# A change to a kernel

A Trainium2 kernel in raw Bass. Each change is traced through the code before it is run; then its result is given, and at the end why.

## The inputs

From the reference program:

~~~python
D_MODEL = 2048
BATCH = 1
SEQ = 256
DEPTH = 1
N_DN_HEADS = 8
DN_HEAD_DIM = 128
DN_WIDTH = N_DN_HEADS * DN_HEAD_DIM
N_FOURIER_GROUPS = 8
FOURIER_GROUP_DIM = 128
FOURIER_WIDTH = N_FOURIER_GROUPS * FOURIER_GROUP_DIM
CONV_WIDTH = 5
CHUNK = 64
D_FF = 4 * D_MODEL
N_BRANCHES = 2
EPS = 1e-6
SPLIT_SIZES = (DN_WIDTH, DN_WIDTH, DN_WIDTH, DN_WIDTH, FOURIER_WIDTH, 4 * N_DN_HEADS, N_BRANCHES * D_MODEL)
IN_WIDTH = int(sum(SPLIT_SIZES))
SPLIT_POINTS = tuple(int(s) for s in np.cumsum(SPLIT_SIZES)[:-1])
N_MEM = 256
BRANCH_W = 1024
N_BRANCH = 3
CHUNK_2 = 128
SG_GROUPS = 8
SG_GROUP_W = BRANCH_W // SG_GROUPS
SSM_GROUP_W = 16
SSM_GROUPS = BRANCH_W // SSM_GROUP_W
SSM_STATE = 64
XA_HEADS = 4
XA_HEAD_DIM = BRANCH_W // XA_HEADS
N_IN = 7 * BRANCH_W + N_BRANCH * D_MODEL
DT_MIN = 1e-3
DT_MAX = 1e-1
EIG_CLIP = 1e-4
_drawn_inputs = setup_inputs
def setup_inputs(seed=0):
    out = dict(first_inputs(seed))
    for name, value in second_inputs(seed + 1).items():
        if name != "x":
            out[name + "_2"] = value
    return out
def setup_inputs(seed=0):
    import zlib
    import numpy as np
    out = dict(_drawn_inputs(seed))
    spreads = {}
    factors = {'g_mix': 3.306,
     'g_dn_head': 6.559,
     'mem_norm_g_2': 8.0,
     'sg_ln_g_2': 30.955,
     'sg_ln_b_2': 200.0,
     'ssm_a_re_2': 64.0,
     'ssm_a_im_2': 24.024,
     'ssm_log_dt_2': 27.656,
     'ssm_b_re_2': 33.912,
     'ssm_b_im_2': 34.272,
     'ssm_c_re_2': 32.52,
     'ssm_c_im_2': 34.688,
     'glu_w_2': 25.193,
     'glu_b_2': 200.0,
     'g_mlp': 8.0,
     'sg_b_2': 5.139,
     'ssm_d_2': 3.3}
    for name, (base, spread) in spreads.items():
        noise = np.random.default_rng([zlib.crc32(name.encode()), seed]).standard_normal(out[name].shape)
        drawn = base * np.exp(spread * noise) if base else spread * noise
        out[name] = __import__('jax').numpy.asarray(drawn.astype(out[name].dtype))
    for name, factor in factors.items():
        out[name] = (out[name] * factor).astype(out[name].dtype)
    return out
~~~

## The kernel

This version passes the check below. Parts that the changes do not touch are left out, as marked.

~~~python
from contextlib import ExitStack
import numpy as np
import concourse.bass as bass
from concourse import mybir
F32 = mybir.dt.float32
F32R = mybir.dt.float32r
ALU = mybir.AluOpType
ACT = mybir.ActivationFunctionType
AX = mybir.AxisListType
P = 128
T = 256
NT = T // P
D = 2048
KD = D // P
W = 1024
KW = W // P
HD = 128
NW = 512
KU = 4
# ... lines 20 to 61 left out
CHUNKS = weight_chunks()
# ... lines 63 to 70 left out
def end(name, n):
    return FIRST[INDEX[(name, n)] + 1]
# ... lines 73 to 121 left out
def schedule():
    s = {}
    put_at = lambda place, *step: s.setdefault(place, []).append(step)
    put = lambda slot, *step: put_at(2 * slot + 1, *step)
    f = end("w_f", 1)
    for part in range(4):
# ... lines 128 to 142 left out
        at = end("w_v", half)
# ... lines 144 to 147 left out
    put(end("w_gate_a", 3) - 1, "load_z")
    for k in range(8):
        put(end("w_gate_a", 3) + 1 if k < 2 else end("w_fourier" if k < 6 else "w_dn_up", (k - 2) % 4) + 1,
            "load_gate", k)
    at = 2 * end("w_gate_a", 3) - 1
    for part, place in enumerate((0, 2, 4, 6)):
# ... lines 154 to 156 left out
    put(end("w_dn_up", 0), "load_x")
    for n in range(4):
        if n:
# ... lines 160 to 166 stand in the diff
            for part in range(4):
                put_at(at + 1 + part, "turn_rows", "mlp", n, part, 4)
            put_at(at + 5, "turn_gain", "mlp", n)
# ... lines 170 to 172 left out
        at = 2 * end(f"w_mlp_down{NPIECE - 1}", 0) + 3 + 8 * n
        for part in range(8):
            put_at(at + part, "turn_rows", "pre", n, part, 2)
# ... lines 176 to 187 stand in the diff
            put_at(2 * e + 9 + part, "mem_turn", t, part)
        for n in range(4):
            put_at(2 * e + 10 + 4 * n, "mem_stats", t, n)
# ... lines 191 to 193 left out
        put(e + 12, "mem_root", t)
    put(end("w_mlp_up", 3) + 20, "load_mem", 1)
    put(end("w_o", 3) + 1, "mlp_root")
# ... lines 197 to 205 left out
    put(a + 1, "final_root")
    for k in range(4):
        put(a + 11 + k, "final_scale", k)
# ... lines 209 to 216 stand in the diff
    a = end("w2_bx", 1) + 1
    put(a - 1, "load_u")
    put(a, "load_b")
    put(a, "ssm_u")
    for i in range(17):
        for part, place in enumerate((0, 2, 3, 5)):
            put_at(2 * (a + 3) + 1 + SSM_PLACES * i + place, "ssm", i, part)
    a += 3 + -(-SSM_PLACES * 17 // 2)
    for i, name in enumerate(("load_av", "load_ln_gb", "load_au", "load_ag")):
        put(a - 1 + i, name)
    put(a + 4, "load_km")
    for part in range(3):
        put_at(2 * a + 4 + 2 * part, "sg_norm", part)
# ... lines 230 to 241 stand in the diff
        put(a + 4 + 3 * h, "xa_score", h)
        put(a + 5 + 3 * h, "xa_prob", h)
        put(a + 6 + 3 * h, "xa_out", h)
    assert a + 16 < end("w2_gate2", 3)
    put(a + 16, "load_xg")
    for k in range(12):
        j, n = (0, 2, 1)[(k - 2) // 4], (k - 2) % 4
        put(end("w2_gate2", 3) + 1 if k < 2 else end(f"w_branch{j}", n) + 1, "load_gate2", k)
    put(end("glu_w", 1), "load_bg")
    put(end("w_branch1", 0), "load_post_g")
    put(end("w2_gate2", 3) - 3, "xa_gate")
    put(end("glu_w", 1), "glu_rest")
    put(end("glu_w", 1) + 2, "glu_gate")
    at = 2 * end("w2_gate2", 3) + 1
    for part in range(16):
        put_at(at + part, "turn_plain", "xo", part)
    put_at(at + 17, "plain_hi", "xo")
    put_at(at + 19, "plain_lo", "xo")
    at = 2 * end("w_branch0", 3) - 1
    for part in range(8):
# ... lines 262 to 270 left out
    def done(self, *names):
        self.count += 1
        for n in names:
            self.new[n] = (self.key, self.count)
        return 1
    def engine_of(self, name):
        return self.old[name][0] if self.old else "act"
    def at(self, *names):
        marks = [self.old[n] if self.old else ("act", 1) for n in names]
        assert len({key for key, _ in marks}) == 1, names
        return max(value for _, value in marks)
# ... lines 282 to 284 left out
KB = 1024
def build(nc, t_in, out, old, new):
    with ExitStack() as ctx:
        sem = lambda n: ctx.enter_context(nc.semaphore(n))
# ... lines 289 to 291 left out
        def at(name, off, shape, dt=F32):
            return nc.alloc_sbuf_tensor_at(name, shape, dt, offset=base + off)
# ... lines 294 to 305 left out
        b_hi, b_lo = [], []
# ... lines 307 to 309 left out
        b_raw = [at(f"b{i}_raw", bb + (16 * i + 8) * KB, [P, KW, T]) for i in range(2)]
# ... lines 311 to 357 left out
        y_rows = region("y_rows", 0, [P, NT, D])
# ... lines 359 to 381 left out
        av = region("av", 0, [P, NT, W])
# ... lines 383 to 386 left out
        km_rows = region("km_rows", 40, [P, NT, W])
        kmT = region("kmT", 0, [P, KW, T])
        vm = region("vm", 40, [P, NT, W])
        xq_rows = region("xq_rows", 8, [P, NT, W])
        xqT = region("xqT", 32, [P, KW, T])
# ... lines 392 to 395 left out
        glu = region("glu", 40, [P, NT, W])
        bg_rows = region("bg_rows", 48, [P, NT, W])
        acc = ctx.enter_context(nc.psum_tensor("acc", [P, 2, NT, NW], F32))
        banks = ctx.enter_context(nc.psum_tensor("banks", [P, 4, NW], F32))
        spilled = nc.dram_tensor("spilled", [len(SPILLS), NT, P, NW], F32).ap()
        act_done, dve_done, pool_done, pe_done = (sem(f"{e}_done") for e in ("act", "dve", "pool", "pe"))
        done = {"act": act_done, "dve": dve_done, "pool": pool_done, "pe": pe_done}
# ... lines 403 to 406 left out
        pe_used = sem("pe_used")
# ... lines 408 to 410 left out
        loaded = {n: sem(f"loaded_{n}") for n in (
            "x_0", "x_1", "x_2", "x_3", "small", "rest", "w_sc", "level", "dft", "z", "gate0", "gate1", "x2", "mem", "g_final", "c",
            "u", "b_in", "av", "au", "ag", "ln_gb", "w_sg", "km", "vm", "xq", "xg",
            "glu_b", "bg", "post_g")}
# ... lines 415 to 450 left out
        def wide_jobs(rows, dst, mode, gains=None, ts_=range(NT), kts=KD):
            return [(rows_src(rows, t, kt), dst(kt, t), mode, gains and wide(gains[:, kt:kt + 4], P))
# ... lines 453 to 456 left out
        A_FREE = {"heads": end("w_gate_a", 3), "mlp": end("w_dn_up", 3), "pre": end("w_mlp_up", 2 * NPIECE - 1)}
        JOBS = {
# ... lines 459 to 462 left out
            "y": wide_jobs(y_rows, b_dst, "plain"),
            "mlp": wide_jobs(x_rows, a_dst, "gain", cols["g_mlp"]),
            "merge": wide_jobs(y_rows, b_dst, "plain"),
        }
        mem_piece = lambda t, n: [x[:, 4 * n:4 * n + 4, t * P:(t + 1) * P] for x in (m_raw, m_hi, m_lo)]
        a_piece = lambda t, n: [x[:, 4 * n:4 * n + 4, t * P:(t + 1) * P] for x in (a_raw, a_hi, a_lo)]
        TURN_GAIN = {"mlp": cols["g_mlp"], "pre": pre_gain}
# ... lines 470 to 475 stand in the diff
            if name in ("w_o", "w_out"):
                return lambda k: (b_hi[k // KW][:, k % KW, :], b_lo[k // KW][:, k % KW, :])
            if name in ("w_fourier", "w_branch0"):
                return lambda k: (b_hi[0][:, k, :], b_lo[0][:, k, :])
            if name in ("glu_w",):
                return lambda k: (b_hi[1][:, k, :], b_lo[1][:, k, :])
            if name.startswith("w_mlp_down"):
                i = int(name[10:]) % 2
                return lambda k: (b_hi[i][:, k, :], b_lo[i][:, k, :])
            if name.startswith("xa_w"):
                return lambda k: (m_hi[:, k, :], m_lo[:, k, :])
            first = KW if name == "w_branch1" else 0
            return lambda k: (a_hi[:, first + k, :], a_lo[:, first + k, :])
# ... lines 489 to 504 left out
        def _(sp):
            me = Side("sp", sp, done, old, new)
            def weight(n):
                if n >= RAW:
                    sp.wait_ge(pe_used, n - RAW + 1)
                sp.dma_start(raw[:, n % RAW, :], t_in["w"][n]).then_inc(landed[n % RAW], 16)
            def load(dst, src, landing):
                sp.dma_start(dst, src).then_inc(landing, 16)
            def load_spilled(dst, matrix, n, landing):
                for t in range(NT):
                    k = (NT * SPILL_OF[INDEX[(matrix, n)]] + t) % RAW
                    sp.wait_ge(spill_stored[k], spills_until(matrix, n, t))
                sp.dma_start(dst, spill(matrix, n)).then_inc(landing, 16)
# ... lines 518 to 520 left out
            def load_z():
                sp.wait_ge(pe_done, me.at("scan1.3.out.PE"))
                sp.wait_ge(dve_done, me.at("scan1.3.out.DVE"))
                load_rows(z_rows[:, :, :, :].rearrange("p t h c -> p t (h c)"), "w_z", loaded["z"])
            def load_gate(k):
                m = "w_gate_f" if k < 4 else "w_gate_a"
                if k < 2:
                    for n in (2, 3):
                        for t in range(NT):
                            sp.wait_ge(spill_stored[(2 * n + t) % RAW], spills_until("w_gate_a", n, t))
                elif k < 6:
                    sp.wait_ge(dve_emptied, emptied(INDEX[("w_fourier", k - 2)], "dve"))
                else:
                    sp.wait_ge(dve_done, me.at(f"w_dn_up{k - 6}.y"))
                load_spilled(gate_in[:, k % 2], m, k % 4, loaded[f"gate{k % 2}"])
            def load_x():
                sp.wait_ge(act_done, me.at("heads.hi"))
                sp.wait_ge(dve_done, me.at("heads.lo"))
                load(x_rows[:, :, :], t_in["x"].rearrange("t p n -> p t n"), loaded["x2"])
# ... lines 540 to 545 stand in the diff
                load(mem_rows[:, :], t_in["mem"][t], loaded["mem"])
            def load_g_final():
                sp.wait_ge(pe_used, end(f"w_mlp_down{NPIECE - 2}", 3))
                load(gain[:, :], t_in["g_final"], loaded["g_final"])
            def load_c():
                sp.wait_ge(dve_done, me.at("pre.T"))
                load(c_in[:, 0], t_in["c_re"], loaded["c"])
                load(c_in[:, 1], t_in["c_im"], loaded["c"])
            def load_u():
                sp.wait_ge(dve_done, me.at("pre.T"))
                load_rows(u_rows, "w2_bx", loaded["u"])
            def load_b():
                for t in range(NT):
                    sp.wait_ge(spill_stored[2 + t], spills_until("xa_wk", 1, t))
                load(b_in[:, :, :, :], t_in["b_in"], loaded["b_in"])
            def load_av():
                sp.wait_ge(pe_done, me.at("ssm16.y"))
                sp.wait_ge(dve_done, me.at("ssm15.DVE"))
                sp.wait_ge(pool_done, me.at("ssm15.POOL"))
                load_rows(av, "w2_av", loaded["av"])
                load(w_sg[:, :, :], t_in["w_sg"], loaded["w_sg"])
# ... lines 567 to 573 stand in the diff
                load_rows(xq_rows, "w2_xq", loaded["xq"])
            def load_xg():
                sp.wait_ge(act_done, me.at("xa3.out"))
                sp.wait_ge(pe_done, me.at("xa3.score"))
                load_rows(xg_rows, "w2_xg", loaded["xg"])
                load(glu_b[:, :], t_in["glu_b"], loaded["glu_b"])
            def load_gate2(k):
                j, n = (0, 2, 1)[k // 4], k % 4
                if k < 2:
                    for c in (2, 3):
                        for t in range(NT):
                            sp.wait_ge(spill_stored[(2 * c + t) % RAW], spills_until("w2_gate2", c, t))
                elif k < 6:
                    sp.wait_ge(dve_emptied, emptied(INDEX[("w_branch0", k - 2)], "dve"))
                else:
                    sp.wait_ge(dve_done, me.at(f"w_branch{(0, 2, 1)[(k - 2) // 4]}{(k - 2) % 4}.y"))
                load_spilled(gate_in[:, k % 2], f"w2_gate{j}", n, loaded[f"gate{k % 2}"])
            def load_bg():
                sp.wait_ge(pe_done, me.at("gelu_rows.T"))
                load_rows(bg_rows, "w2_bg", loaded["bg"])
            def load_post_g():
                sp.wait_ge(dve_done, me.at("glu.T"))
                load(post_gain[:, :], t_in["post_g"], loaded["post_g"])
            def store(i):
                k = SPILL_OF[i]
                for t in range(NT):
                    sp.wait_ge(act_emptied, emptied(i, "act") - NT + t + 1)
                    b = (NT * k + t) % RAW
                    src = stage_b if CHUNKS[i][0].startswith("xa_w") else stage
                    sp.dma_start(spilled[k, t], src[:, b, :]).then_inc(spill_stored[b], 16)
# ... lines 604 to 636 left out
            for t, n0, n1 in FINAL_DVE:
                sp.wait_ge(dve_done, me.at(f"out{t}{n0}"))
                sp.dma_start(out[0, t * P:(t + 1) * P, n0 * NW:n1 * NW], y_rows[:, t, n0 * NW:n1 * NW])\
                    .then_inc(out_stored, 16)
            sp.wait_ge(out_stored, 16 * len(FINAL_DVE))
        @block.scalar
        def _(act):
# ... lines 644 to 646 left out
            def split(n):
                act.wait_ge(landed[n % RAW], 16 * (n // RAW + (n % RAW > 0)))
                if n >= HIGH:
                    act.wait_ge(pe_used, n - HIGH + 1)
                act.activation(w_hi[:, n % HIGH, :], raw[:, n % RAW, :], ACT.Copy)\
                   .then_inc(hi_split, 1)
            def quarter(n, k):
                c = slice(k * NW, (k + 1) * NW)
                act.wait_ge(landed[n] if n else quarter_landed[k], 16)
                act.activation(w_hi[:, n, c], raw[:, n, c], ACT.Copy).then_inc(early_hi, 1)
            def job(tag, j):
                src, dst, mode, g = JOBS[tag][j]
# ... lines 659 to 676 left out
            def mem_hi(t, n):
                turned_rows, hi, _ = mem_piece(t, n)
                act.wait_ge(dve_done, me.at(f"mem{t}.{n}.gain"))
                act.activation(hi, turned_rows, ACT.Copy).then_inc(act_done, me.done(f"mem{t}.{n}.hi", f"mem{t}.hi"))
            def turn_hi(tag, n):
                act.wait_ge(pe_used, A_FREE[tag])
# ... lines 683 to 687 left out
            def rows_in(tag, n):
                if tag in A_FREE:
                    act.wait_ge(pe_used, A_FREE[tag])
# ... lines 691 to 699 left out
            def heads_in(j):
                act.wait_ge(pe_used, A_FREE["heads"])
# ... lines 702 to 706 left out
            def empty(i):
# ... lines 708 to 710 left out
                act.wait_ge(pe_used, FIRST[i + 1])
# ... lines 712 to 719 left out
                for t in range(NT):
                    src, func = acc[:, i % 2, t, :], ACT.Copy
# ... lines 722 to 728 left out
                    elif name == "w_mlp_up":
                        dst, func = hidden[:, t, (n % 2) * NW:(n % 2 + 1) * NW], ACT.Relu
# ... lines 731 to 737 left out
                    act.activation(dst, src, func, scale=rms(norm, t)).then_inc(act_emptied, 1)
            def tables():
                act.wait_ge(loaded["rest"], 16)
                act.wait_ge(loaded["w_sc"], 16)
# ... lines 742 to 747 stand in the diff
                for q, t in halves():
                    at = (slice(None), slice(4 * q, 4 * q + 4), slice(t * P, (t + 1) * P))
                    act.activation(hi[at], raw_rows[at], ACT.Copy).then_inc(act_done, me.done(f"{tag}.hi"))
            def scalars(part):
                if part == 0:
                    act.wait_ge(pe_done, me.at("scT.proj"))
                    act.activation(scT[0:32, :], bank_of("scT", 0)[0:32, 0:T], ACT.Copy)\
# ... lines 755 to 810 left out
            def conv_back(half, x):
                for t in range(NT):
                    act.wait_ge(pe_done, me.at(f"v{half}.T{t}"))
                    for c in range(2):
                        rs = slice(64 * c, 64 * c + 64)
                        act.activation(v_mix[rs, (t + c) % 2], four(bank_of(f"v{half}", t)[rs, :]), ACT.Copy)\
                            .then_inc(act_done, me.done(f"v{half}.rows{t}"))
# ... lines 818 to 838 left out
            def ssm_small(part):
                T_ = lambda i: ssm_t[:, i, :]
                if part == 0:
                    act.wait_ge(pe_used, end(f"w_mlp_down{NPIECE - 1}", 3))
# ... lines 843 to 849 left out
            def ssm_u():
                for j in range(4):
                    t, q = j // 2, j % 2
                    act.wait_ge(pe_done, me.at(f"uT.{j}.T"))
                    act.activation(uT[:, 4 * q:4 * q + 4, t * P:(t + 1) * P], four(bank_of("uT", j)), ACT.Copy)\
# ... lines 855 to 861 left out
            def gelu_turn():
                act.wait_ge(act_done, me.here())
                act.wait_ge(pe_done, me.at("sg_mix.PE"))
# ... lines 865 to 872 stand in the diff
                    act.activation(dst[:, 4 * q:4 * q + 4, t * P:(t + 1) * P], four(bank_of(tag, j)), ACT.Copy,
                        scale=scale)\
                        .then_inc(act_done, me.done(f"{tag}.{j}.t"))
            def xa_score(h):
# ... lines 877 to 883 left out
            def xa_prob(h):
                act.wait_ge(pe_done, me.at(f"xa{h}.PT"))
                act.activation(flat(probT[:, :, :]), bank_of("xp", h), ACT.Copy)\
                    .then_inc(act_done, me.done(f"xa{h}.pT"))
            def xa_out(h):
                act.wait_ge(pe_done, me.at(f"xa{h}.O"))
                act.activation(flat(xqT[:, 2 * h:2 * h + 2, :]), bank_of("xo_", h), ACT.Copy)\
                    .then_inc(act_done, me.done(f"xa{h}.out"))
            def glu_rest():
                act.wait_ge(dve_emptied, emptied(INDEX[("glu_w", 1)], "dve"))
                act.activation(flat(glu[:, :, :]), flat(glu[:, :, :]), ACT.Sigmoid)\
                    .then_inc(act_done, me.done("glu.sig"))
            steps = {"tables": tables, "scalars": scalars, "decays": decays, "fourier": fourier, "conv_in": conv_in, "conv_silu": conv_silu, "conv_root": conv_root,
# ... lines 897 to 899 left out
                     "x_in": lambda n: rows_in("x", n), "y_in": lambda n: rows_in("y", n),
                     "mlp_in": lambda n: rows_in("mlp", n) if n == 3 else None,
                     "merge_in": lambda n: rows_in("merge", n), "mem_hi": mem_hi, "turn_hi": turn_hi,
                     "x_root": lambda: root("x", RMS["x"], NT), "mlp_root": lambda: root("mlp", RMS["mlp"], NT),
                     "mem_root": lambda t: root(f"mem{t}", RMS["mem"] + t, 1),
                     "final_root": lambda: root("final", RMS["final"], NT),
                     "pre_root": lambda: root("pre", RMS["pre"], NT),
# ... lines 907 to 914 stand in the diff
            def slot_work(n):
                run_steps(me, steps, 2 * n)
                if n + AHEAD < UNITS:
# ... lines 918 to 927 left out
        def _(pool):
# ... lines 929 to 1027 left out
            def ssm_small(part):
# ... lines 1029 to 1031 left out
                pool.wait_ge(dve_done, me.at("pre.lo"))
                pool.wait_ge(pe_used, end("xa_wk", 1))
# ... lines 1034 to 1044 left out
        def _(dve):
# ... lines 1046 to 1048 left out
            def split(n):
                dve.wait_ge(hi_split, n + 1 - EARLY)
                dve.tensor_tensor(w_lo[:, n % RAW, :], raw[:, n % RAW, :], w_hi[:, n % HIGH, :].bitcast(F32),
                                  ALU.subtract).then_inc(lo_split, 1)
# ... lines 1053 to 1057 left out
            def job(tag, j, part=None):
                src, dst, mode, g = JOBS[tag][j]
                if mode == "plain":
                    dve.wait_ge(act_done, me.at(f"{tag}.{j}.hi"))
                    dve.tensor_tensor(dst[1], four(bank_of(tag, j)), dst[0].bitcast(F32), ALU.subtract)\
                        .then_inc(dve_done, me.done(f"{tag}.{j}.lo", f"{tag}.lo"))
# ... lines 1064 to 1069 left out
                if mode == "gain" and part != "lo":
                    if ts_user[k]:
                        dve.wait_ge(act_done, me.at(f"{ts_user[k]}.hi"))
                        if part == "tmp":
                            dve.wait_ge(dve_done, me.at(f"{ts_user[k]}.lo"))
# ... lines 1075 to 1082 left out
                dve.tensor_tensor(dst[1], four(ts[:, k, :]), dst[0].bitcast(F32), ALU.subtract)\
                    .then_inc(dve_done, me.done(f"{tag}.{j}.lo", f"{tag}.lo"))
                ts_user[k] = f"{tag}.{j}"
            def turn_strips(rows, raw_rows, first, count, done_as):
                for o in range(first, first + count):
                    strip, d = o // 4, o % 4
                    at, to = slice(32 * strip, 32 * strip + 32), slice(32 * d, 32 * d + 32)
                    src = rows[at].rearrange("p t (k d i) -> p d t k i", d=4, i=32)[:, d]
                    dst = raw_rows[to].rearrange("p k (t c) -> p t k c", t=NT)[:, :, :, at]
                    dve.transpose(dst, src).then_inc(dve_done, me.done(*done_as))
# ... lines 1093 to 1099 left out
            def turn_rows(tag, n, part, count):
                if part == 0:
                    name = "w_o" if tag == "mlp" else f"w_mlp_down{NPIECE - 1}"
                    dve.wait_ge(dve_emptied, emptied(INDEX[(name, n)], "dve"))
                    dve.wait_ge(pe_used, A_FREE[tag])
# ... lines 1105 to 1112 left out
            def turn_lo(tag, n):
                for t in range(NT):
                    turned_rows, hi, lo = a_piece(t, n)
                    dve.wait_ge(act_done, me.at(f"{tag}.{2 * n + t}.hi"))
                    dve.tensor_tensor(lo, turned_rows, hi.bitcast(F32), ALU.subtract)\
                        .then_inc(dve_done, me.done(f"{tag}.{2 * n + t}.lo", f"{tag}.lo"))
            def mem_turn(t, part):
# ... lines 1120 to 1123 left out
                src = mem_rows[at, :].rearrange("p (k d i) -> p d k i", d=4, i=32)[:, d]
                dst = m_raw[to, :, t * P + 32 * strip:t * P + 32 * strip + 32]
                dve.transpose(dst, src).then_inc(dve_done, me.done(f"mem{t}.T"))
# ... lines 1127 to 1131 left out
            def mem_lo(t, n):
                turned_rows, hi, lo = mem_piece(t, n)
                dve.wait_ge(act_done, me.at(f"mem{t}.{n}.hi"))
                dve.tensor_tensor(lo, turned_rows, hi.bitcast(F32), ALU.subtract)\
                    .then_inc(dve_done, me.done(f"mem{t}.lo"))
            def hidden_lo(p, j, t):
                turned_rows, hi, lo = piece(p, j, t)
                dve.wait_ge(act_done, me.at(f"hidden{p}.{j}.{t}.hi"))
                dve.tensor_tensor(lo, turned_rows, hi.bitcast(F32), ALU.subtract)\
                    .then_inc(dve_done, me.done(f"hidden{p}.{j}.lo"))
            def heads_in(j):
                dve.wait_ge(pe_used, A_FREE["heads"])
                job("heads", j)
            def stats_in(rows, n, base=0):
                for t, r in enumerate(rows):
                    o = base + 24 * t + 6 * n
                    dve.bn_stats(st_[:, o:o + 6], r[:, n * NW:(n + 1) * NW]).then_inc(dve_done, me.done())
# ... lines 1149 to 1166 left out
            def rows_in(tag, n):
# ... lines 1168 to 1171 left out
                if tag in A_FREE:
                    dve.wait_ge(pe_used, A_FREE[tag])
# ... lines 1174 to 1204 left out
            def final_scale(k):
# ... lines 1206 to 1214 left out
                for n in (2 * h, 2 * h + 1):
                    o = 24 * t + 6 * n
                    dve.bn_stats(st_[:, o:o + 6], x_rows[:, t, n * NW:(n + 1) * NW]).then_inc(dve_done, me.done())
# ... lines 1218 to 1225 left out
            def empty(i):
# ... lines 1227 to 1229 left out
                dve.wait_ge(pe_used, FIRST[i + 1])
# ... lines 1231 to 1233 left out
                for t in range(NT):
                    src = acc[:, i % 2, t, :]
# ... lines 1236 to 1262 left out
                    else:
                        if n == 0 and t == 0:
                            dve.wait_ge(loaded["post_g"], 16)
                            dve.wait_ge(pe_done, me.at("merge.T"))
                        o = 24 * t + 6 * n
                        dve.bn_stats(st_[:, o:o + 6], src).then_inc(dve_done, me.done())
# ... lines 1269 to 1277 left out
            def scalars(part):
# ... lines 1279 to 1289 left out
                if part == 3:
                    dve.wait_ge(act_done, me.at("sc.ln", "sc.ealog"))
                    dve.wait_ge(dve_done, me.here())
                    dve.tensor_tensor(xa, xa, tmp_b, ALU.subtract).then_inc(dve_done, me.done())
# ... lines 1294 to 1296 left out
            def fourier(g):
                if g >= 1:
                    dve.wait_ge(act_done, me.at(f"fourier{g}.hi"))
                    dve.tensor_tensor(b_lo[0][:, g - 1, :], bank_of("f_out", g)[:, 0:T],
                        b_hi[0][:, g - 1, :].bitcast(F32), ALU.subtract)\
                        .then_inc(dve_done, me.done(f"fourier{g}.lo"))
# ... lines 1303 to 1453 left out
            def heads_norm(part):
                rows = lambda x: x[:, :, :, :].rearrange("p t h c -> p (t h) c")
                dve.wait_ge(dve_done, me.here())
                if part == 0:
                    dve.wait_ge(pe_done, me.at("scan1.3.out.PE"))
                    dve.tensor_tensor(rows(heads), rows(o_rows), rows(o_rows), ALU.mult).then_inc(dve_done, me.done())
                if part == 1:
                    dve.tensor_reduce(st_[:, 64:80], rows(heads), AX.X, ALU.add).then_inc(dve_done, me.done())
# ... lines 1462 to 1474 left out
                if part == 3:
                    dve.wait_ge(loaded["z"], 32)
                    dve.tensor_tensor(rows(heads), rows(heads), rows(z_rows), ALU.mult)\
                        .then_inc(dve_done, me.done("heads.rows"))
            def ssm_small(part):
                T_ = lambda i: ssm_t[:, i, :]
                re, im = T_(8), cols["a_im"]
                if part == 0:
# ... lines 1483 to 1492 left out
                    dve.tensor_scalar(T_(9), T_(9), MAGIC, MAGIC, ALU.add, ALU.subtract).then_inc(dve_done, me.done())
# ... lines 1494 to 1502 left out
                if part == 1:
# ... lines 1504 to 1557 left out
                    dve.tensor_tensor(T_(20), T_(20), T_(21), ALU.subtract).then_inc(dve_done, me.done())
                    dve.wait_ge(dve_done, me.here())
                    dve.tensor_tensor(T_(20), T_(20), T_(18), ALU.mult).then_inc(dve_done, me.done())
                if part == 2:
                    dve.wait_ge(pe_used, end("xa_wk", 1))
# ... lines 1563 to 1583 left out
                if part >= 3:
# ... lines 1585 to 1616 left out
                    dve.tensor_tensor(new_cur[0], T_(26), T_(27), ALU.subtract).then_inc(dve_done, me.done())
                    dve.wait_ge(dve_done, me.here())
                    dve.tensor_scalar(new_cur[1], T_(28), 2.0, None, ALU.mult).then_inc(dve_done, me.done())
            def ssm(i, part):
# ... lines 1621 to 1624 left out
                if i <= 15 and part == 0:
# ... lines 1626 to 1636 left out
                    dve.tensor_tensor(pr[3], bu[0], s_, ALU.mult).then_inc(dve_done, me.done(f"ssm{i}.turned"))
# ... lines 1638 to 1670 left out
            def sg_norm(part):
                rows = [av[:, t, :] for t in range(NT)]
                if part == 0:
                    dve.wait_ge(loaded["av"], 32)
# ... lines 1675 to 1677 left out
                if part == 1:
                    dve.wait_ge(act_done, me.at("sgn.rinv"))
                    for t in range(NT):
                        dve.tensor_scalar(rows[t], rows[t], st_[:, 48 + 2 * t:49 + 2 * t], st_[:, 64 + t:65 + t],
                                          ALU.subtract, ALU.mult).then_inc(dve_done, me.done())
# ... lines 1683 to 1686 left out
                if part == 2:
                    dve.wait_ge(dve_done, me.here())
                    dve.tensor_tensor(av[:, :, :], av[:, :, :], many(ln_gb[:, 1, :], NT), ALU.add)\
                        .then_inc(dve_done, me.done("sg.vn"))
            def sg_mix(part):
                if part == 0:
                    dve.wait_ge(pe_done, me.at("sg_mix.PE"))
                    for j in range(4):
                        t, q = j // 2, j % 2
                        dve.tensor_tensor(four(av[:, t, q * NW:(q + 1) * NW]), four(bank_of("sgm", j)),
                                          wide(cols["sg_b"][:, 4 * q:4 * q + 4], P), ALU.add)\
                            .then_inc(dve_done, me.done("sg.biased"))
# ... lines 1699 to 1703 left out
                if part == 2:
                    dve.wait_ge(dve_done, me.here())
                    dve.wait_ge(loaded["ag"], 32)
                    dve.tensor_tensor(flat(av[:, :, :]), flat(av[:, :, :]), flat(ag[:, :, :]), ALU.mult)\
                        .then_inc(dve_done, me.done("sg.gated"))
            def gelu_turn():
                dve.wait_ge(act_done, me.at("gelu.hi"))
                dve.tensor_tensor(b_lo[1][:, :, :], uT[:, :, :], b_hi[1][:, :, :].bitcast(F32), ALU.subtract)\
                    .then_inc(dve_done, me.done("gelu.lo"))
            def xa_score(h):
# ... lines 1714 to 1727 left out
            def xa_gate():
                dve.wait_ge(act_done, me.at("xa3.out"))
                dve.wait_ge(loaded["xg"], 32)
# ... lines 1731 to 1742 stand in the diff
                    if tag == "xo":
                        t = o // 16
# ... lines 1745 to 1751 stand in the diff
                raw_rows, hi, lo = PLAIN[tag]
                dve.wait_ge(act_done, me.at(f"{tag}.hi"))
                for q, t in halves():
                    at = (slice(None), slice(4 * q, 4 * q + 4), slice(t * P, (t + 1) * P))
                    dve.tensor_tensor(lo[at], raw_rows[at], hi[at].bitcast(F32), ALU.subtract)\
                        .then_inc(dve_done, me.done(f"{tag}.lo"))
            def glu_rest():
                dve.wait_ge(act_done, me.at("glu.sig"))
                for j in range(4):
                    t, q = j // 2, j % 2
                    dve.wait_ge(pe_done, me.at(f"gr.{j}.T"))
                    o = glu[:, t, q * NW:(q + 1) * NW]
                    dve.tensor_tensor(o, o, bank_of("gr", j), ALU.mult).then_inc(dve_done, me.done())
            def glu_gate():
                dve.wait_ge(dve_done, me.here())
                dve.wait_ge(loaded["bg"], 32)
                dve.tensor_tensor(flat(glu[:, :, :]), flat(glu[:, :, :]), flat(bg_rows[:, :, :]), ALU.mult)\
                    .then_inc(dve_done, me.done("glu.rows"))
            def tables():
# ... lines 1771 to 1773 left out
                dve.tensor_tensor(flat(w_sc_lo[:, :, :]), w_sc[:, :], flat(w_sc_hi[:, :, :]).bitcast(F32), ALU.subtract)\
                    .then_inc(dve_done, me.done("w_sc.lo"))
            steps = {"tables": tables, "scalars": scalars, "fourier": fourier, "conv_in": conv_in,
                     "conv_norm": conv_norm, "conv_root": conv_root, "key_rows": key_rows, "decay": decay, "turn": turn, "solve_x": solve_x,
                     "scan_in": scan_in, "scan_out": scan_out, "heads_norm": heads_norm, "heads_in": heads_in,
                     "x_in": lambda n: rows_in("x", n), "y_in": lambda n: rows_in("y", n), "x_stats": x_stats,
# ... lines 1780 to 1782 left out
                     "merge_in": lambda n: rows_in("merge", n),
# ... lines 1784 to 1786 left out
                     "mlp_root": lambda: inverse("mlp", NT, 4, RMS["mlp"]),
                     "mem_root": lambda t: inverse(f"mem{t}", 1, 4, RMS["mem"] + t, 96),
# ... lines 1789 to 1795 stand in the diff
            def slot_work(n):
                run_steps(me, steps, 2 * n)
                if n + AHEAD < UNITS:
# ... lines 1799 to 1803 left out
            last, cs = len(CHUNKS) - 1, slice(3 * NW, 4 * NW)
            for t in range(NT):
                src = acc[:, last % 2, t, :]
                if t == 0:
                    dve.wait_ge(pe_done, me.at("last.t0"))
                else:
                    dve.wait_ge(pe_used, UNITS)
                o = 24 * t + 18
                dve.bn_stats(st_[:, o:o + 6], src).then_inc(dve_done, me.done())
                inverse(f"out{t}", 1, 4, RMS["out"] + t, 24 * t)
                dve.tensor_tensor(y_rows[:, t, cs], src, post_gain[:, cs], ALU.mult).then_inc(dve_done, me.done(f"y_last{t}"))
# ... lines 1815 to 1822 left out
        def _(pe):
# ... lines 1824 to 1835 left out
            def operand_ready(name, u):
                tag = {"w_f": "x", "w_o": "y", "w_mlp_up": "mlp", "w2_bx": "pre", "w_out": "merge"}.get(name)
                if tag and (name != "w_f" or u >= EARLY):
                    pe.wait_ge(act_done, me.at(f"{tag}.{2 * u + 1}.hi"))
                    pe.wait_ge(dve_done, me.at(f"{tag}.{2 * u + 1}.lo"))
# ... lines 1841 to 1846 left out
                if tag:
                    pe.wait_ge(act_done, me.at(f"{tag}.hi"))
                    pe.wait_ge(dve_done, me.at(f"{tag}.lo"))
            def unit(n, part):
# ... lines 1851 to 1869 left out
                for k, t in order:
# ... lines 1871 to 1873 left out
                    hi, lo = op(KU * u + k)
# ... lines 1875 to 1878 left out
                    first, last = u == 0 and k == 0, u == units - 1 and k == KU - 1
# ... lines 1880 to 1883 left out
                    if n < EARLY:
                        pe.wait_ge(dve_done, me.at(f"x.{2 * u + t}.lo"))
# ... lines 1886 to 1888 left out
                if part == 1:
                    ins.then_inc(pe_used, 1)
            def job(tag, j):
                src, _, mode, _ = JOBS[tag][j]
# ... lines 1893 to 1900 left out
            def y_in(n):
                pe.wait_ge(dve_done, me.at(f"w_dn_up{n}.y"))
# ... lines 1903 to 1910 left out
            def merge_in(n):
                pe.wait_ge(dve_done, me.at(f"w_branch1{n}.y"))
                job("merge", 2 * n)
                job("merge", 2 * n + 1)
            def heads_in(j):
                pe.wait_ge(dve_done, me.at("heads.rows"))
                job("heads", j)
            def scalars(part):
                if part == 0:
                    pe.wait_ge(loaded["rest"], 16)
                    pe.wait_ge(act_done, me.at("w_sc.hi"))
                    pe.wait_ge(dve_done, me.at("w_sc.lo"))
# ... lines 1923 to 2082 left out
            def turned(tag, src, readers="t"):
                for j in range(4):
                    t, q = j // 2, j % 2
                    b = take_bank(tag, j, f"{tag}.{j}.{readers}")
                    for r in range(4):
                        ins = pe.transpose(b[:, r * P:(r + 1) * P], src(t, 4 * q + r), ident)
                    ins.then_inc(pe_done, me.done(f"{tag}.{j}.T", f"{tag}.T"))
# ... lines 2090 to 2098 left out
            def ssm(i, part):
# ... lines 2100 to 2112 left out
                if i >= 1 and part == 1:
# ... lines 2114 to 2119 left out
                    for z in range(2):
                        for g in range(2):
                            rs = slice(64 * (j % 2) + 32 * g, 64 * (j % 2) + 32 * g + 32)
# ... lines 2123 to 2125 left out
            def sg_mix(part):
                if part:
                    return
                pe.wait_ge(dve_done, me.at("sg.vn"))
                pe.wait_ge(pool_done, me.at("w_sg.masked"))
                for j in range(4):
                    t, q = j // 2, j % 2
                    b = take_bank("sgm", j, "sg.biased")
                    for r in range(4):
                        g = 4 * q + r
# ... lines 2136 to 2142 stand in the diff
                        ins = pe.matmul(b[:, t * T:(t + 1) * T], xqT[:, 2 * h + k, t * P:(t + 1) * P], kmT[:, 2 * h + k, :],
                                        start=k == 0, stop=k == 1)
                ins.then_inc(pe_done, me.done(f"xa{h}.S", f"xa{h}.score"))
            def xa_prob(h):
# ... lines 2147 to 2161 left out
            def glu_rest():
                for j in range(4):
                    t, q = j // 2, j % 2
                    b = take_bank("gr", j, "glu.rows")
# ... lines 2166 to 2174 stand in the diff
            steps = {"scalars": scalars, "decays": decays, "fourier": fourier, "conv_in": conv_in, "conv_norm": conv_norm,
                     "conv_back": conv_back, "key_rows": key_rows, "gram": gram, "decay": decay, "turn": turn,
                     "solve_y": solve_y, "solve_x": solve_x, "scan_in": scan_in, "scan_new": scan_new,
# ... lines 2178 to 2184 stand in the diff
            x_in(0)
            def slot_work(n):
                unit(n, 0)
# ... lines 2188 to 2193 left out
def chunk_of(st, d):
    c = st if d == 0 else 3 - st
    return c, c // 2, slice(64 * (c % 2), 64 * (c % 2) + 64)
def stream(a):
    k, n = a.shape
    return a.reshape(k // (KU * P), KU, P, n // NW, NW).transpose(3, 0, 2, 1, 4).reshape(-1, P, UE)
# ... lines 2200 to 2266 left out
~~~

## The check

Each version is built for the chip and then run in the instruction-level simulator with its race detector on. The run must end, and the outputs must be finite and agree with the reference within bounds. A version can fail by a data race, a semaphore race, a deadlock, NaN or inf, wrong values, a read of memory that it has not written, or a refusal by the build. The simulator fills memory that was never written with NaN and refuses most reads of bytes that still belong to an earlier tile. The race detector takes semaphore waits and drains, with what follows from them, as order. Queue order serves between TensorE's matmuls and transposes, except in the row-tile case below; on another engine it does not order a compute instruction's write after an earlier compute instruction's read, whatever the distance. It also counts as data races, when nothing orders them, two engines on one PSUM bank and 32-partition quadrant, reads included; two matmuls from different row tiles of one tiling mode into one bank and quadrant; and two Pool instructions in which different Q7 cores both read or both write the same 16 partitions, the cores being counted from each operand's start partition. A wait on an engine's compute instruction covers its earlier compute instructions. Most reads of SBUF or PSUM bytes last written under another tensor's name are refused, padding included.

## Change 1, to the kernel above

~~~diff
--- before.py
+++ after.py
@@ -160,7 +160,8 @@
             put_at(0 if n == 1 else 2 * n - 3, "x_in", n)
         if n >= EARLY:
             put_at(2 * n - 4, "x_scaled", n)
-        put_at(2 * end("w_dn_up", n) + 2, "y_in", n)
+        if n:
+            put_at(2 * end("w_dn_up", n) + 2, "y_in", n)
         at = 2 * end("w_o", n) + 1
         put_at(at, "mlp_in", n)
         if n < 3:
@@ -176,12 +177,19 @@
         put_at(at + 9, "turn_gain", "pre", n)
         put_at(at + 10, "turn_hi", "pre", n)
         put_at(at + 12, "turn_lo", "pre", n)
-        put_at(2 * end("w_branch1", n) + 2, "merge_in", n)
+        if n:
+            put_at(2 * end("w_branch1", n) + 2, "merge_in", n)
     put_at(7, "x_stats")
     put_at(8, "x_root")
     put_at(8, "tables")
     f = end("w_dn_up", 3)
     put(f + 1, "load_mem", 0)
+    for tag, name in (("y", "w_dn_up"), ("merge", "w_branch1")):
+        at = 2 * end(name, 0) + 2
+        for part in range(6):
+            put_at(at + part, "turn_first", tag, part)
+        put_at(at + 6, "first_hi", tag)
+        put_at(at + 8, "first_lo", tag)
     for t in range(NT):
         e = end("w_mlp_up", 3 + 4 * t)
         for part in range(16):
@@ -209,8 +217,8 @@
     put(a + 15, "pre_root")
     p = NPIECE - 1
     put(end(f"w_mlp_down{p}", 2) - 2, "load_g_final")
-    put(end("xa_wv", 1) + 2, "ssm_small", 0)
-    put(end("xa_wv", 1) + 4, "ssm_small", 1)
+    put(end("xa_wv", 0) - 2, "ssm_small", 0)
+    put(end("xa_wv", 0) + 1, "ssm_small", 1)
     for part in range(2, 11):
         put_at(2 * end("xa_wk", 1) - 2 + 2 * part, "ssm_small", part)
     put(end("xa_wk", 1) - 1, "load_c")
@@ -230,12 +238,12 @@
         put_at(2 * a + 11 + 2 * part, "sg_mix", part)
     for part in range(8):
         put_at(2 * a + 17 + part, "turn_plain", "sg", part)
+        put_at(2 * a + 25 + part, "turn_plain", "km", part)
     put_at(2 * a + 26, "plain_hi", "sg")
     put_at(2 * a + 28, "plain_lo", "sg")
     put(a + 10, "gelu_turn")
     a = max(a + 13, end("w2_xg", 1) + 1)
     put(a - 1, "load_xq")
-    put(a, "xa_k")
     put(a + 1, "load_vm")
     put(a + 2, "xa_q")
     for h in range(4):
@@ -470,6 +478,7 @@
         piece = lambda p, j, t: [x[p % 2][:, 4 * j:4 * j + 4, t * P:(t + 1) * P] for x in (b_raw, b_hi, b_lo)]
         PLAIN = {"sg": (b_raw[0][:, :, :], b_hi[0][:, :, :], b_lo[0][:, :, :]),
                  "xo": (a_raw[:, 0:KW, :], a_hi[:, 0:KW, :], a_lo[:, 0:KW, :]),
+                 "km": (kmT[:, :, :],),
                  "glu": (a_raw[:, KW:, :], a_hi[:, KW:, :], a_lo[:, KW:, :])}
         halves = lambda: [(q, t) for q in range(2) for t in range(NT)]
         def operand(name):
@@ -540,6 +549,7 @@
             def load_mem(t):
                 if t == 0:
                     sp.wait_ge(pe_done, me.at("y.T"))
+                    sp.wait_ge(dve_done, me.at("y.first.T"))
                 else:
                     sp.wait_ge(dve_done, me.at("mem0.T"))
                     sp.wait_ge(dve_done, me.at("mem0.inv"))
@@ -567,7 +577,7 @@
             def load_km():
                 load_rows(km_rows, "xa_wk", loaded["km"])
             def load_vm():
-                sp.wait_ge(pe_done, me.at("km.T"))
+                sp.wait_ge(dve_done, me.at("km.T"))
                 load_rows(vm, "xa_wv", loaded["vm"])
             def load_xq():
                 sp.wait_ge(dve_done, me.at("sg.gated"))
@@ -742,6 +752,11 @@
                 act.activation(flat(w_sc_hi[:, :, :]), w_sc[:, :], ACT.Copy).then_inc(act_done, me.done("w_sc.hi"))
                 act.wait_ge(loaded["level"], 16)
                 act.activation(levels[:, :], level_in[:, :], ACT.Copy).then_inc(act_done, me.done("levels"))
+            def first_hi(tag):
+                act.wait_ge(dve_done, me.at(f"{tag}.first.T"))
+                for t in range(NT):
+                    at = (slice(None), slice(0, 4), slice(t * P, (t + 1) * P))
+                    act.activation(b_hi[0][at], b_raw[0][at], ACT.Copy).then_inc(act_done, me.done(f"{tag}.{t}.hi"))
             def plain_hi(tag):
                 raw_rows, hi, _ = PLAIN[tag]
                 act.wait_ge(dve_done, me.at(f"{tag}.T"))
@@ -865,8 +880,6 @@
                 act.wait_ge(dve_done, me.at("sg.gated"))
                 act.activation(b_hi[1][:, :, :], uT[:, :, :], ACT.Copy).then_inc(act_done, me.done("gelu.hi"))
             def turned(tag, dst, scale):
-                if tag == "km":
-                    act.wait_ge(dve_done, me.at("sg.T"))
                 for j in range(4):
                     t, q = j // 2, j % 2
                     act.wait_ge(pe_done, me.at(f"{tag}.{j}.T"))
@@ -907,8 +920,8 @@
                      "hidden_square": hidden_square,
                      "ssm_small": ssm_small, "ssm_u": ssm_u, "ssm": ssm,
                      "sg_norm": lambda part: root("sgn", 64, NT) if part == 0 else None,
-                     "gelu_turn": gelu_turn, "plain_hi": plain_hi,
-                     "xa_k": lambda: turned("km", kmT, 1.0), "xa_q": lambda: turned("xq", xqT, 1.0 / 16),
+                     "gelu_turn": gelu_turn, "plain_hi": plain_hi, "first_hi": first_hi,
+                     "xa_q": lambda: turned("xq", xqT, 1.0 / 16),
                      "xa_score": xa_score, "xa_prob": xa_prob, "xa_out": xa_out,
                      "glu_rest": glu_rest}
             rows_in("x", 0)
@@ -1731,12 +1744,28 @@
                 dve.tensor_tensor(xqT[:, :, :].rearrange("p (h t) c -> p h t c", t=NT), xqT[:, :, :].rearrange("p (h t) c -> p h t c", t=NT),
                     xg_rows[:, :, :].rearrange("p t (h c) -> p h t c", h=4), ALU.mult)\
                     .then_inc(dve_done, me.done("xo.rows"))
+            def turn_first(tag, part):
+                name = {"y": "w_fourier", "merge": "w_branch0"}[tag]
+                if part == 0:
+                    dve.wait_ge(pe_used, end(name, 3))
+                    dve.wait_ge(dve_done, me.at("w_dn_up0.y" if tag == "y" else "w_branch10.y"))
+                turn_strips(y_rows[:, :, 0:NW], b_raw[0][:, 0:4, :], 3 * part, min(3, 16 - 3 * part), (f"{tag}.first.T",))
+            def first_lo(tag):
+                for t in range(NT):
+                    at = (slice(None), slice(0, 4), slice(t * P, (t + 1) * P))
+                    dve.wait_ge(act_done, me.at(f"{tag}.{t}.hi"))
+                    dve.tensor_tensor(b_lo[0][at], b_raw[0][at], b_hi[0][at].bitcast(F32), ALU.subtract)\
+                        .then_inc(dve_done, me.done(f"{tag}.{t}.lo"))
             def turn_plain(tag, part):
                 raw_rows = PLAIN[tag][0]
                 if part == 0:
                     if tag == "xo":
                         dve.wait_ge(pe_used, end("w2_gate2", 3))
-                    dve.wait_ge(dve_done, me.at({"sg": "sg.gated", "xo": "xo.rows", "glu": "glu.rows"}[tag]))
+                    if tag == "km":
+                        dve.wait_ge(loaded["km"], 32)
+                        dve.wait_ge(dve_done, me.at("sg.T"))
+                    else:
+                        dve.wait_ge(dve_done, me.at({"sg": "sg.gated", "xo": "xo.rows", "glu": "glu.rows"}[tag]))
                 for o in range(2 * part, 2 * part + 2):
                     strip, d = o // 4 % 4, o % 4
                     at, to = slice(32 * strip, 32 * strip + 32), slice(32 * d, 32 * d + 32)
@@ -1745,7 +1774,7 @@
                         src = xqT[at, :, :].rearrange("p (h t) (m d i) -> p d t h m i", t=NT, m=2, i=32)[:, d, t]
                         dst = raw_rows[to].rearrange("p (h m) c -> p h m c", m=2)[:, :, :, t * P + 32 * strip:t * P + 32 * strip + 32]
                     else:
-                        src = (av if tag == "sg" else glu)[at, :, :].rearrange("p t (k d i) -> p d t k i", d=4, i=32)[:, d]
+                        src = {"sg": av, "km": km_rows, "glu": glu}[tag][at, :, :].rearrange("p t (k d i) -> p d t k i", d=4, i=32)[:, d]
                         dst = raw_rows[to].rearrange("p k (t c) -> p t k c", t=NT)[:, :, :, at]
                     dve.transpose(dst, src).then_inc(dve_done, me.done(f"{tag}.T"))
             def plain_lo(tag):
@@ -1789,7 +1818,7 @@
                      "final_root": final_root, "final_scale": final_scale, "pre_root": pre_root,
                      "hidden_turn": hidden_turn, "hidden_lo": hidden_lo,
                      "ssm_small": ssm_small, "ssm": ssm, "sg_norm": sg_norm, "sg_mix": sg_mix,
-                     "gelu_turn": gelu_turn, "xa_score": xa_score, "turn_plain": turn_plain, "plain_lo": plain_lo,
+                     "gelu_turn": gelu_turn, "xa_score": xa_score, "turn_plain": turn_plain, "turn_first": turn_first, "first_lo": first_lo, "plain_lo": plain_lo,
                      "xa_gate": xa_gate, "glu_rest": glu_rest, "glu_gate": glu_gate}
             dve.wait_ge(loaded["small"], 16)
             rows_in("x", 0)
@@ -2136,7 +2165,8 @@
                         ins = pe.matmul(b[:, r * P:(r + 1) * P], w_sg[:, g, :], av[:, t, g * P:(g + 1) * P], start=True, stop=True)
                     ins.then_inc(pe_done, me.done(f"sg_mix.{j}", "sg_mix.PE"))
             def xa_score(h):
-                pe.wait_ge(act_done, me.at("km.3.t", "xq.3.t"))
+                pe.wait_ge(dve_done, me.at("km.T"))
+                pe.wait_ge(act_done, me.at("xq.3.t"))
                 b = take_bank("xs", h, f"xa{h}.exp")
                 for t in range(NT):
                     for k in range(2):
@@ -2166,9 +2196,6 @@
                     for r in range(4):
                         ins = pe.transpose(b[:, r * P:(r + 1) * P], uT[:, 4 * q + r, t * P:(t + 1) * P], ident)
                     ins.then_inc(pe_done, me.done(f"gr.{j}.T", "gelu_rows.T"))
-            def xa_k():
-                pe.wait_ge(loaded["km"], 32)
-                turned("km", lambda t, k: km_rows[:, t, k * P:(k + 1) * P])
             def xa_q():
                 pe.wait_ge(loaded["xq"], 32)
                 turned("xq", lambda t, k: xq_rows[:, t, k * P:(k + 1) * P])
@@ -2178,7 +2205,7 @@
                      "scan_out": scan_out,
                      "heads_in": heads_in, "x_in": x_in, "y_in": y_in, "mlp_in": mlp_in,
                      "ssm_u": ssm_u, "ssm": ssm, "sg_mix": sg_mix,
-                     "xa_k": xa_k, "xa_q": xa_q, "xa_score": xa_score, "xa_prob": xa_prob,
+                     "xa_q": xa_q, "xa_score": xa_score, "xa_prob": xa_prob,
                      "xa_out": xa_out, "glu_rest": glu_rest,
                      "merge_in": merge_in}
             pe.wait_ge(loaded["small"], 16)
~~~

### Trace

1. Inventory of the diff, in order.
- `schedule`: `y_in` and `merge_in` lose n=0.
- `turn_first` (6 parts), `first_hi` and `first_lo` are added for "y" and "merge".
- `ssm_small` parts 0 and 1 move to `end("xa_wv", 0) - 2` and `+ 1`.
- `turn_plain` "km" gets 8 parts at `2 * a + 25 + part`, and `xa_k` goes.
- `PLAIN["km"]` holds `kmT` only.
- `load_mem(0)` gains a wait on `y.first.T`. `load_vm` waits on DVE `km.T` instead of PE.
- ACT: `first_hi` is new, and the `sg.T` wait in `turned` goes.
- DVE: `turn_first`, `first_lo` and the km branch are new.
- PE: `xa_score` waits on DVE `km.T`, and `xa_k` with its `loaded["km"]` wait goes.

2. Coverage of `turn_first`. `turn_strips(..., 3 * part, min(3, 16 - 3 * part), ...)`: part 0 does o=0,1,2, part 2 does 6,7,8, and part 5 does only 15. That makes 16 blocks, strip o//4 and d o%4. The source `y_rows[:, :, 0:NW]` splits into k=4, d=4, i=32; the destination `b_raw[0][:, 0:4, :]` has t=2. Each instruction moves 2·4·32 = 256 elements per partition on 32 partitions, in 32×32 blocks, which is what the Trainium skill says VectorE can transpose (SBUF to SBUF). Every byte of k 0..3 is written under the name `b_raw` before `first_hi` reads it. There is only one input, so the rule on two inputs in different quadrants does not arise.

3. Is the source ready? Part 0 waits on DVE's own `w_dn_up0.y` or `w_branch10.y`. The second is the string f"w_branch1{n}.y" at n=0, which PE `merge_in` formerly used. The read after the write has a semaphore, so nothing leans on DVE queue order.

4. Is the destination free? `b_raw[0]` lies at `bb + 8 * KB`; the b_lo address is left out, but may be the same bytes. The readers of `b_hi[0]`/`b_lo[0]` are `w_fourier` and `w_branch0`, and part 0 waits on `pe_used, end(name, 3)` for exactly those. `w_dn_up` reads the a buffers, as do `w_branch1` (second half) and `w_branch2`; `glu_w` reads b[1]. Earlier DVE writes such as `fourier{g}.lo` precede those PE reads through `operand_ready`'s waits.

5. The hi and lo steps. `first_hi` waits on the last `first.T`, so all 16 transposes have landed, and it writes `b_hi[0]` k 0..3, t=0 then t=1. `first_lo` waits on `{tag}.{t}.hi` for each t. If lo shares bytes with raw, t=0 overwrites columns 0..127 while ACT may still read columns 128..255, which are disjoint bytes. DVE's own transposes are ordered for it too, since ACT waited on them first.

6. Consumer. `operand_ready("w_o", 0)` asks for `y.1.hi` and `y.1.lo`; `w_out` asks for `merge.1.*`. The new steps record `{tag}.0` and `{tag}.1`. `y.hi` and `y.lo` still come from later jobs.

7. Places. With K=1024 and KU=4, a `w_dn_up` chunk has 2 units. Let e=end("w_dn_up",0). `turn_first` sits at 2e+2..2e+7, `first_hi` at 2e+8 and `first_lo` at 2e+10. `y_in(1)` is at 2e+6, before `first_hi`. Does ACT then write `b_hi[0][:, 4:8]` without a wait for `w_fourier`? It reads a bank after the PE transpose, which follows the `w_fourier` matmuls on PE; PE matmuls complete in program order, so that wait covers them. At 2e+10 `y_in(2)` stands before `first_lo`, and its ACT half is also after `first_hi`, so no cycle. `w_o` begins at slot e+6, after slot e+5. `turn_rows("mlp")` uses the same offset 2·end+2 after its chunk's emptying, so emptying precedes `turn_first`.

8. Overwrites of `y_rows`. `load_mem(0)` now waits on both PE `y.T` and DVE `y.first.T`. In the `w_out` emptying, DVE waits for `merge.T` from PE, which no longer covers columns 0..511. A DVE write there after DVE's own transposes needs more than queue order. `first_lo` waits on `merge.0.hi`, and ACT signalled that only after waiting on `merge.first.T`, so the reads are ordered before it.

9. `km`. Part 0 waits on `loaded["km"], 32` (the value PE used) and on `sg.T`. `kmT` is at region 0 with 8·256·4 = 8 KB, the same span as `av` (2·1024·4). PE reads of `av` end before `sg_mix.PE`, which DVE waits on, and `turn_plain("sg")` reads are covered by `sg.T`. Parts 0..7 do o=0..15, and for t in both halves the pattern fills all 8 k. `kmT` is fully written under its own name.

10. Removed waits. ACT's `sg.T` wait also preceded the `xqT` copies. `xqT` is at 32, not over `av`. `load_xq` waits on `sg.gated`, PE waits on the xq load, and ACT waits on PE, so `ag` and `au` readers are ordered. `uT` is still read later by `glu_rest`, so it cannot share live bytes there. `load_vm` overwrites `km_rows` at 40, whose only reader is now DVE, and it waits on `km.T`.

11. Can `load_vm` hang SP? The second a is max(a+13, ...), so `load_vm` may be at slot a+14, while the last km part is at 2a+32, slot a+16. SP then blocks until DVE gets through slots a+14 and a+15, whose splits need weights n+AHEAD already issued. SP's loop, RAW and AHEAD are left out. `weight` waits on `pe_used, n - RAW + 1`, so SP issues up to RAW units ahead. A slack of about two slots is needed; it cannot be shown from the printed lines. `xa_score(0)` at slot a+17 is after a+16.

12. `ssm_small`. Part 0 on ACT waits on `pe_used, end(w_mlp_down last, 3)`. If `xa_wv` follows it with 4 units per chunk, the new place is about two slots after that end, with no backward wait. Part 2 still waits on `end("xa_wk", 1)`. The address of `ssm_t` and DVE's part 0 waits are left out. The old place also fell before the last `pre` turns and `final_scale`, so `x_rows` and `gain` were already live beside it.

13. Banks. PE takes fewer banks for "y", "merge" and "km". `take_bank` is left out; each remaining call names its reader.

14. Weighing. No printed line yields a certain fault. The riskiest new access is DVE's transpose into `b_raw[0]`, closed by `dve.wait_ge(pe_used, end(name, 3))`. The later overwrite of `y_rows` is closed through `first_lo`'s wait on ACT. What remains is SP's slack at `load_vm` and the hidden `ssm_small` neighbours. The forecast is a pass.

Verdict before the run: it passes the check (chance of passing: 77 in 100).

### Result

The version passed the check. It also gave the right result on a Trainium2 chip.

## Why change 1 passed

A near version failed with a data race:

~~~text
RaceCondition: Single-core race (core 0)
WRITE(kmT_125) without proper synchronization with prior op READ(av_119) which is DVE instruction #1773, but this WRITE is only synchronized with DVE instructions through #1772.
Prior Instruction I-6774 : DVE StreamTranspose out=[dt.float32@b0_raw_59_set+32:[[2048, 32], [128, 2], [256, 8], [1, 32]]] in=[dt.float32@av_119_set+65536:[[2048, 32], [128, 16], [1, 32]]]  update:S[dve_done]++1
Current Instruction I-6796 : DVE StreamTranspose out=[dt.float32@kmT_125_set+65536:[[2048, 32], [128, 2], [256, 8], [1, 32]]] in=[dt.float32@km_rows_124_set+32:[[2048, 32], [128, 16], [1, 32]]]  update:S[dve_done]++1
~~~

From that version to this one:

~~~diff
--- before.py
+++ after.py
@@ -1764,4 +1764,5 @@
                     if tag == "km":
                         dve.wait_ge(loaded["km"], 32)
+                        dve.wait_ge(dve_done, me.at("sg.T"))
                     else:
                         dve.wait_ge(dve_done, me.at({"sg": "sg.gated", "xo": "xo.rows", "glu": "glu.rows"}[tag]))
~~~

The weakest place is the new km transpose. `kmT` and `av` both sit at region offset 0, and each takes 8 KB per partition (8·256·4 and 2·1024·4 bytes). `turn_plain("sg")` reads `av` on DVE, then `turn_plain("km")` writes `kmT` on the same engine. The line that keeps it right is `dve.wait_ge(dve_done, me.at("sg.T"))`. `me.at` gives the count of the last sg transpose, and a wait on a compute instruction covers its engine's earlier compute instructions.

The near version lacks only that line. Its message names a DVE StreamTranspose reading `av_119`, instruction #1773, and a later DVE StreamTranspose writing `kmT_125`, ordered only through #1772. The deciding rule comes from the check and the message: on DVE, queue order does not order a write after an earlier read. `loaded["km"]` says only that `km_rows` has landed. The Trainium skill calls VectorE strict FIFO, yet says its DRAIN is no data-visibility fence. Its measured case is a read after a write, so it does not settle this pair on a chip; the near version has no chip run here.

Before the change, ACT wrote `kmT` after its own `sg.T` wait in `turned`. The change removes that wait, and the DVE line replaces it.

The trace in hindsight. The forecast was right. Step 9 decided it: `turn_plain("sg")` reads "are covered by `sg.T`", the very pair in the near message.

Step 4 is false in "The readers of `b_hi[0]`/`b_lo[0]` are `w_fourier` and `w_branch0`": `operand` also gives `b_hi[0]` and `b_lo[0]` to `w_o`, `w_out` and the even `w_mlp_down` pieces.

Step 11's SP doubt and step 12's `ssm_small` doubt are settled by the clean end of the run. Step 12's distances and its claim about the old place are guesses on a left-out chunk order. Step 7's two units per chunk, step 10's layout and step 13's banks also lean on left-out lines.

To carry over. When a copy moves from one engine to another and its destination aliases an older buffer, check that the new writer waits on the last read of the old bytes, even if that read is on the same VectorE queue.
